# Two layers of gated FFNs, three-branch token mixing and per-layer embedding gates

A Trainium2 kernel in Tile, and a series of changes to it. Each change is traced through the code, then its result is given.

The kernel first runs `Kern` dry to list the weight units in order of use, places the weights in that order, and then emits the real instructions. Each product with a weight unit is made of three float32r matmuls over a high and a low part (`mm3`, `mm_s`); most up-projections and gates use seven block products instead of eight (`s_pair`). Weight units come in on the sync queue, some with an accumulating load on the gpsimd queue, and the vector and scalar engines split them a few units before use. Results land in four two-bank PSUM tiles handed out in turn by `bank` and `ring_bank`. Much of the other work is queued on `self.later` and `self.bg` and emitted by `tick`, once per weight unit, or by `flush`, so the order of emission decides which write each read sees.

## The kernel

This version passes the check below.

~~~python
from collections import deque
import numpy as np
import concourse.bass as bass
import concourse.tile as tile
from concourse import mybir
F32 = mybir.dt.float32
F32R = mybir.dt.float32r
AF = mybir.ActivationFunctionType
ALU = mybir.AluOpType
PSUM = bass.MemoryType.PSUM
P = 128
L = 2
D = 1024
KD = D // P
SEQ = 512
NS = 8
TS = 4
T = SEQ + NS * TS
HT = T // 2
DFF = 2816
NFF = DFF // P
FF_PARTS = (4, 6, 6, 6)
NPLE = 2
G = 4
EPS = 1e-6
WINS = (2, 4, 8, 16)
LB = 15
CB = 2
PCOLS = LB + SEQ
QCOLS = NS * (LB + TS)
CCOLS = CB + SEQ
UC = 512
UT = UC // P
NSLOT = 85
LOADS = 5
USE_MERGE = 51
AHEAD = 5
MAX_AHEAD = 24
EXTRA = 0, 2, 0, 2, 0, 2, 2
N_PLAIN = 4
FF_BG = 3
RMS_AT = 6, 13
RMS_AT0 = 16, 2
TOK0 = T - P
GN_FFN1, GN_MIX, GN_FFN2, GN_PLE = range(4)
PB_GF = L * 4 * KD
PB_CS = PB_GF + KD
PB_CW = PB_CS + L * G
PB_IC = PB_CW + L * 3 * G
PB_N = PB_IC + LB
SI_C = G * NS * CB
SI_N = SI_C + G * NS * LB
SO_CP = 0
SO_CS = SO_CP + G * CB
SO_CN = SO_CS + G * NS * CB
SO_PP = 0
SO_PS = SO_PP + G * LB
SO_PN = SO_PS + G * NS * LB
Z_U, Z_V, Z_B, Z_C, Z_XB, Z_XC, Z_G = 0, 4, 8, 12, 16, 20, 24
PRODUCTS = (("W21", "B11"), ("R3", "T2"), ("W22", "B21"), ("R1", "T1"), ("R2", "T3"), ("R4", "B22"), ("W12", "T4"))
N_WEIGHTS = L * (2 * (D * 2 * DFF + DFF * D) + D * 48 * P + 3 * SEQ * D + G * P * P + 2 * D * D + NPLE * P * D)
def _places(seq):
    places = []
    off = 0
    for i, (kind, spec) in enumerate(seq):
        if kind == "P" or spec[0] == 0:
            u0 = i
            at, off = off, off + P * UC * (1 if kind == "P" else 4)
        places.append((at, u0))
    assert off == N_WEIGHTS
    return places
class Null:
    def __getattr__(self, name):
        return self
    def __call__(self, *a, **k):
        return self
    def __getitem__(self, i):
        return self
NULL = Null()
class Kern:
    def __init__(self, nc, ins, outs, sb, pp, plan=None):
        self.nc, self.ins, self.outs = nc, ins, outs
        self.sb = sb
        self.dry = plan is None
        self.seq, self.use = ([], [0]) if self.dry else plan
        self.used = 0
        self.held = ()
        self.extra = 0
        self.names = 0
        self.free = deque(range(NSLOT))
        self.owner = {}
        self.x = [self.mk([P, T], f"x{i}") for i in range(KD)]
        self.ps = [pp.tile([P, 2, 512], F32, tag=f"ps{i}", name=f"ps{i}") for i in range(4)]
        self.psi = 0
        self.rstd = self.mk([P, T], "rstd")
        self.acc = self.mk([P, T], "acc")
        self.cols = self.mk([P, 40], "cols")
        self.ident = self.mk([P, P], "ident")
        self.ones = self.mk([P, P], "ones")
        self.par = self.mk([P, PB_N], "par")
        self.wst = self.mk([P, G, P], "wst")
        self.wsd = self.mk([P, G, NS * TS], "wsd")
        self.mv = self.mk([P, 5, 8], "mv")
        self.cst = self.mk([P, NS * (CB + TS)], "cst")
        self.cso = self.mk([P, SO_CN], "cso")
        self.u = -1
        self.cur = None
        self.left = 0
        self.n_st = [0, 0, 0, 0]
        self.raw = {}
        self.ops = {}
        self.start = True
        self.later = []
        self.bg = deque()
        self.bg_ticks = 1
        self.bg_credit = 0
        if not self.dry:
            self.places = _places(self.seq)
    def mk(self, shape, name, dt=F32):
        return self.sb.tile(shape, dt, tag=name, name=name)
    def slot(self, dt=F32, shape=(P, T)):
        self.used += 1
        if self.dry:
            self.use[-1] = max(self.use[-1], self.used)
            return NULL, 0
        return self.alloc(dt, shape)
    def alloc(self, dt, shape=(P, T)):
        i = self.free.popleft()
        self.names += 1
        return self.sb.tile(list(shape), dt, tag=f"s{i}", name=f"s{i}_{self.names}"), i
    def drop(self, *slots):
        self.used -= len(slots)
        if not self.dry:
            self.release(slots)
    def release(self, slots):
        self.free.extend(s[1] for s in slots)
    def bank(self, n=2):
        t = [self.ps[(self.psi + i) % 4] for i in range(n)]
        self.psi += n
        return t
    def tick(self):
        due = [f for n, f in self.later if n <= 1]
        self.later = [(n - 1, f) for n, f in self.later if n > 1]
        for f in due:
            f()
        self.bg_credit += len(self.bg) / self.bg_ticks
        self.bg_ticks = max(1, self.bg_ticks - 1)
        while self.bg and self.bg_credit > 0:
            self.bg_credit -= 1
            self.bg.popleft()()
    def background(self, fs, ticks):
        self.bg.extend(fs)
        self.bg_ticks = ticks
        self.bg_credit = 0
    def flush(self):
        while self.bg or self.later:
            while self.bg:
                self.bg.popleft()()
            self.tick()
    def weight(self, u):
        kind, spec = self.seq[u]
        return (PRODUCTS[spec[0]][0] if kind == "S" else ""), *self.places[u]
    def new_raw(self, w, u0, readers):
        t = self.alloc(F32)
        self.raw[w, u0] = [t, readers]
        return t[0][:, :UC]
    def read_raw(self, w, u0):
        return self.raw[w, u0][0][0][:, :UC]
    def done_raw(self, w, u0):
        r = self.raw[w, u0]
        r[1] -= 1
        if r[1] == 0:
            self.release((r[0],))
            del self.raw[w, u0]
    def load(self, u):
        w, at, u0 = self.weight(u)
        dma = self.nc.sync.dma_start
        def src(i=0, n=1):
            return self.ins["wts"][at:at + P * UC * n].rearrange("(p c) -> p c", c=UC * n)[:, i * UC:(i + 1) * UC]
        if w == "":
            dma(out=self.new_raw(w, u0, 1), in_=src())
        elif w in ("W12", "W21", "W22"):
            t = self.new_raw(w, u0, 1 if w == "W12" else 2)
            dma(out=t, in_=src(("W11", "W12", "W21", "W22").index(w), 4))
        if w in ("R3", "R2"):
            w = "R1" if w == "R3" else w
            t = self.new_raw(w, u0, 2 if w == "R1" else 1)
            dma(out=t, in_=src(0, 4))
            self.nc.gpsimd.dma_start(out=t, in_=src(1 if w == "R1" else 2, 4), accum_op=ALU.add)
    def split_add(self, u):
        w, _, u0 = self.weight(u)
        if w in ("R3", "R4"):
            a, b = ("R1", "W21") if w == "R3" else ("R3", "W22")
            self.nc.vector.tensor_add(self.new_raw(w, u0, 2 if w == "R3" else 1), self.read_raw(a, u0), self.read_raw(b, u0))
            self.done_raw(a, u0)
            self.done_raw(b, u0)
    def split_hi(self, u):
        w, _, u0 = self.weight(u)
        self.ops[u] = a, b = self.alloc(F32R), self.alloc(F32R)
        self.nc.scalar.activation(a[0][:, :UC], self.read_raw(w, u0), AF.Copy)
    def split_lo(self, u):
        w, _, u0 = self.weight(u)
        hi, lo = (t[0][:, :UC] for t in self.ops[u])
        self.nc.vector.tensor_sub(lo, self.read_raw(w, u0), hi.bitcast(F32))
        self.done_raw(w, u0)
    def stage(self, i):
        u = self.n_st[i]
        if i and self.n_st[i - 1] <= u:
            self.stage(i - 1)
        (self.load, self.split_add, self.split_hi, self.split_lo)[i](u)
        self.n_st[i] += 1
    def unit(self, entry):
        self.u += 1
        if self.dry:
            self.seq.append(entry)
            self.use.append(self.used)
            return NULL, NULL
        self.release(self.held)
        to = self.u + AHEAD
        for v in range(self.n_st[3], self.n_st[3] + self.extra):
            if to < v <= self.u + MAX_AHEAD and self.fits(v + 1):
                to = v
        for i, d in ((3, 0), (2, 1), (1, 2), (0, 2 + LOADS)):
            while self.n_st[i] <= min(to + d, len(self.seq) - 1):
                self.stage(i)
        self.held = self.ops.pop(self.u)
        return tuple(t[0][:, :UC] for t in self.held)
    def fits(self, v):
        return all(self.use[t + 1] + 2 * (v - t + 1) + LOADS + 4 <= NSLOT for t in range(self.u, min(v + 1, len(self.seq))))
    def take(self, name, l, k, m, n=1):
        if self.left == 0:
            entry = ["P", []] if self.dry else self.seq[self.u + 1]
            self.cur = self.unit(entry)
            self.tick()
            self.left = UT
        assert n <= self.left
        o = UT - self.left
        self.left -= n
        if self.dry:
            self.seq[-1][1].extend((name, l, k, m + i) for i in range(n))
        hi, lo = self.cur
        return hi[:, o * P:(o + n) * P], lo[:, o * P:(o + n) * P]
    def mm3(self, ps, w, xs, first, last):
        wh, wl = w
        xh, xl = xs
        for i, (a, b) in enumerate(((wl, xh), (wh, xh), (wh, xl))):
            for h in range(2):
                bh = b[h] if isinstance(b, tuple) else b[:, h * HT:(h + 1) * HT]
                self.nc.tensor.matmul(ps[:, h, :HT], a, bh,
                                      start=first and i == 0, stop=last and i == 2)
    def gemm(self, outs, kouter=False, hooks=()):
        pst = self.bank(len(outs))
        hooks = dict(hooks)
        n = 0
        if kouter:
            order = [(k, i) for k in range(len(outs[0][3])) for i in range(len(outs))]
        else:
            order = [(k, i) for i, o in enumerate(outs) for k in range(len(o[3]))]
        for k, i in order:
            name, l, m, xs, k0 = outs[i]
            self.mm3(pst[i], self.take(name, l, k0 + k, m), xs[k], k == 0, k == len(xs) - 1)
            n += 1
            if n in hooks:
                hooks[n]()
        return pst
    def mm_s(self, ps, w, xs, q, first, last):
        wh, wl = (a[:, q * P:(q + 1) * P] for a in w)
        xh, xl = xs
        for i, (a, b) in enumerate(((wl, xh), (wh, xh), (wh, xl))):
            self.nc.tensor.matmul(ps, a, b, start=first and i == 0, stop=last and i == 2)
    def s_unit(self, i, name, l, m1, m2):
        assert self.left == 0
        return self.unit(("S", (i, name, l, m1, m2)))
    @staticmethod
    def pv(ps):
        return ps[:, :, :HT]
    @staticmethod
    def v2(ap):
        return ap.rearrange("p (h c) -> p h c", h=2)
    def split_to(self, src, hi, lo, scale=None):
        nc = self.nc
        if scale is None:
            nc.scalar.activation(hi, src, AF.Copy)
            nc.vector.tensor_sub(lo, src, hi.bitcast(F32))
        else:
            nc.scalar.activation(hi, src, AF.Copy, scale=scale)
            nc.vector.scalar_tensor_tensor(lo, src, scale, hi.bitcast(F32), op0=ALU.mult, op1=ALU.subtract)
    def rpair(self):
        return self.slot(F32R), self.slot(F32R)
    def split_new(self, src, scale=None):
        a, b = self.rpair()
        hi, lo = a[0][:, :], b[0][:, :]
        self.split_to(src, hi, lo, scale)
        return (hi, lo), (a, b)
    def gain(self, l, which, m):
        o = (l * 4 + which) * KD + m
        return self.par[:, o:o + 1]
    def sumsq(self, m):
        nc = self.nc
        if m == 0:
            nc.scalar.activation(self.acc[:, :], self.x[m][:, :], AF.Square)
        else:
            s = self.slot()
            nc.scalar.activation(s[0][:, :], self.x[m][:, :], AF.Square)
            nc.vector.tensor_add(self.acc[:, :], self.acc[:, :], s[0][:, :])
            self.drop(s)
    def next_in(self, nxt, ms, gain):
        if gain is not None:
            for i in ms:
                ap, sl = self.split_new(self.x[i][:, :], gain(i))
                nxt[0].append(ap)
                nxt[1].extend(sl)
        for i in ms:
            self.sumsq(i)
    def s_inputs(self, gain, full=False):
        nc = self.nc
        h1, h2 = slice(0, HT), slice(HT, T)
        sets, tiles, sl, zs = [], [], [], []
        def steps(q):
            st = {}
            sets.append({})
            def load():
                st["e"] = [self.slot() for _ in range(2)]
                for i in range(2):
                    m = 2 * q + i
                    nc.vector.scalar_tensor_tensor(st["e"][i][0][:, :], self.x[m][:, :], gain(m), self.rstd[:, :],
                                                   op0=ALU.mult, op1=ALU.mult)
            def own(hi, lo=None):
                sl.extend((hi, lo) if lo else (hi,))
                return hi[0], (lo or hi)[0]
            def hi_b():
                E1, E2 = (e[0] for e in st["e"])
                a, b = own(*self.rpair()), own(*self.rpair())
                if full:
                    st["b"] = [(E1[:, :], a[0][:, :], a[1][:, :])]
                    tiles.append((a[0][:, :], a[1][:, :]))
                else:
                    z = self.slot(F32R)
                    zs.append(z)
                    z = z[0]
                    st["b"] = [(E1[:, h1], a[0][:, h1], a[1][:, h1]), (E1[:, h2], z[:, h1], z[:, h2])]
                    tiles.append(((a[0][:, h1], z[:, h1]), (a[1][:, h1], z[:, h2])))
                st["b"].append((E2[:, :], b[0][:, :], b[1][:, :]))
                tiles.append((b[0][:, :], b[1][:, :]))
                for src, hi, lo in st["b"]:
                    nc.scalar.activation(hi, src, AF.Copy)
                st["a"] = a
                for n, t, h in (("B11", a, h1), ("B21", b, h1), ("B22", b, h2)):
                    sets[q][n] = (t[0][:, h], t[1][:, h])
            def lo_b():
                for src, hi, lo in st["b"]:
                    nc.vector.tensor_sub(lo, src, hi.bitcast(F32))
            def sums():
                A, E = (e[0] for e in st["e"])
                st["t"] = self.slot()
                B = st["t"][0]
                nc.vector.tensor_sub(A[:, h1], A[:, h1], A[:, h2])
                nc.vector.tensor_sub(B[:, h2], A[:, h2], E[:, h2])
                nc.vector.tensor_add(B[:, h1], E[:, h2], A[:, h1])
                nc.vector.tensor_sub(A[:, h2], E[:, h1], B[:, h1])
                self.drop(st["e"][1])
            def hi_t():
                A, B = st["e"][0][0], st["t"][0]
                c = own(*self.rpair())
                if full:
                    d = own(*self.rpair())
                    t1, t4 = ((d[0][:, h], d[1][:, h]) for h in (h1, h2))
                    st["h"] = ((A[:, :], d[0][:, :], d[1][:, :]), (B[:, :], c[0][:, :], c[1][:, :]))
                else:
                    a, d = st["a"], own(self.slot(F32R))
                    t1, t4 = (a[0][:, h2], a[1][:, h2]), (d[0][:, h1], d[1][:, h2])
                    st["h"] = ((A[:, h1], *t1), (B[:, :], c[0][:, :], c[1][:, :]), (A[:, h2], *t4))
                for src, hi, lo in st["h"]:
                    nc.scalar.activation(hi, src, AF.Copy)
                sets[q].update(T1=t1, T2=(c[0][:, h1], c[1][:, h1]), T3=(c[0][:, h2], c[1][:, h2]), T4=t4)
            def lo_t():
                for src, hi, lo in st["h"]:
                    nc.vector.tensor_sub(lo, src, hi.bitcast(F32))
                self.drop(st["e"][0], st["t"])
            return load, hi_b, lo_b, sums, hi_t, lo_t
        fs = [steps(q) for q in range(KD // 2)]
        n = len(fs)
        def order(lo, hi):
            return [fs[d - i + lo][i] for d in range(n + hi - lo) for i in range(lo, hi) if 0 <= d - i + lo < n]
        return sets, tiles, sl, zs, order(0, 3) + order(3, 6)
    def tok0(self, i):
        return i * P if i < 4 else TOK0
    def inv_sqrt(self, v, s, r, t):
        nc = self.nc
        nc.scalar.activation(s, v, AF.Sqrt)
        nc.vector.reciprocal(r, s)
        nc.vector.tensor_mul(t, r, r)
        nc.vector.tensor_mul(t, t, v)
        nc.vector.tensor_scalar(t, t, -0.5, 1.5, op0=ALU.mult, op1=ALU.add)
        nc.vector.tensor_mul(r, r, t)
    def rms_sum(self, ps):
        nc = self.nc
        for i in range(5):
            t0 = self.tok0(i)
            nc.tensor.matmul(ps[:, i:i + 1], self.acc[:, t0:t0 + P], self.ones[:, 0:1], start=True, stop=True)
        v = self.cols[:, 0:5]
        r = self.cols[:, 16:21]
        nc.vector.tensor_scalar(v, ps[:, 0:5], 1.0 / D, EPS, op0=ALU.mult, op1=ALU.add)
        self.inv_sqrt(v, self.cols[:, 8:13], r, self.cols[:, 24:29])
        self.diag = self.slot()
        dg = self.diag[0]
        for i in range(4):
            nc.vector.tensor_scalar_mul(dg[:, i * P:(i + 1) * P], self.ident[:, :], r[:, i:i + 1])
        nc.vector.tensor_scalar_mul(dg[:, SEQ:], self.ident[:, P - NS * TS:], r[:, 4:5])
    def rms_bc(self, ps, pd):
        nc = self.nc
        for i in range(4):
            nc.tensor.matmul(ps[:, i * P:(i + 1) * P], self.ones[:, :], self.diag[0][:, i * P:(i + 1) * P], start=True, stop=True)
        nc.tensor.matmul(pd, self.ones[:, :], self.diag[0][:, SEQ:], start=True, stop=True)
        nc.scalar.activation(self.rstd[:, :SEQ], ps, AF.Copy)
        nc.scalar.activation(self.rstd[:, SEQ:], pd, AF.Copy)
        self.drop(self.diag)
    def rms_hooks(self, then=None):
        st = {}
        start, self.start = self.start, False
        def first():
            st["ps"], = self.bank(1)
            self.rms_sum(st["ps"][:, 0, :])
            if start:
                self.later.append((RMS_AT0[1], second))
        def second():
            self.rms_bc(st["ps"][:, 0, :], st["ps"][:, 1, :NS * TS])
            if then:
                self.background(*then)
        if start:
            return ((RMS_AT0[0], first),)
        return tuple(zip(RMS_AT, (first, second)))
    def scaled(self, ps):
        t = self.slot()
        self.nc.vector.tensor_mul(self.v2(t[0][:, :]), self.pv(ps), self.v2(self.rstd[:, :]))
        return t
    def ring_bank(self):
        n = self.psi
        self.psi += 1
        return self.ps[n % 4][:, n // 4 % 2, :]
    def s_pair(self, name, l, m1, m2, sets, s1, s2):
        nc = self.nc
        h1, h2 = slice(0, HT), slice(HT, T)
        q_ = self.slot()
        q1, V = q_[0][:, h1], q_[0][:, h2]
        a, b = s1[0], s2[0]
        for i, (w, x) in enumerate(PRODUCTS):
            bk = self.ring_bank()[:, :HT]
            wt = self.s_unit(i, name, l, m1, m2)
            for q, xs in enumerate(sets):
                self.mm_s(bk, wt, xs[x], q, q == 0, q == len(sets) - 1)
            if w == "W21":
                nc.scalar.activation(q1, bk, AF.Copy)
            elif w == "R3":
                nc.vector.tensor_sub(V, bk, q1)
            elif w == "W22":
                nc.vector.tensor_add(b[:, h1], bk, q1)
            elif w == "R1":
                b5 = bk
            elif w == "R2":
                nc.vector.tensor_add(a[:, h1], bk, V)
                nc.vector.tensor_sub(V, V, b5)
                nc.vector.tensor_sub(a[:, h2], a[:, h1], b5)
            elif w == "R4":
                nc.vector.tensor_sub(b[:, h2], bk, V)
            else:
                nc.vector.tensor_add(a[:, h1], a[:, h1], bk)
            self.tick()
        self.drop(q_)
    def ff_group(self, up, l, j, xg, plain, hs, hsl, then=None, scaled=True):
        nc = self.nc
        t_, o_ = self.slot(), self.slot()
        t, o = t_[0], o_[0]
        a, b = self.rpair()
        hi, lo = a[0][:, :], b[0][:, :]
        hs.append((hi, lo))
        hsl.extend((a, b))
        def dz():
            nc.scalar.activation(t[:, :], t[:, :], AF.Silu)
        def d1():
            nc.vector.tensor_mul(o[:, :], o[:, :], t[:, :])
        def d2():
            nc.scalar.activation(hi, o[:, :], AF.Copy)
        def d3():
            nc.vector.tensor_sub(lo, o[:, :], hi.bitcast(F32))
            self.drop(t_, o_)
        if plain:
            start = self.start
            pg, pu = self.gemm([(up, l, j, xg, 0), (up, l, NFF + j, xg, 0)], kouter=plain == 1,
                               hooks=self.rms_hooks(then=then) if plain == 1 else ())
            def e0():
                nc.vector.tensor_mul(self.v2(t[:, :]), self.pv(pg), self.v2(self.rstd[:, :]))
            def ez():
                nc.scalar.activation(self.v2(t[:, :]), self.pv(pg), AF.Silu)
            def e1():
                nc.vector.tensor_mul(self.v2(o[:, :]), self.pv(pu), self.v2(t[:, :]))
            def e2():
                nc.vector.tensor_mul(o[:, :], o[:, :], self.rstd[:, :])
            fin = (e0, dz, e1, e2, d2, d3) if not scaled else (ez, e1, d2, d3)
            if start:
                fin = (None,) * (RMS_AT0[1] - 1) + fin
        else:
            self.s_pair(up, l, NFF + j, j, xg, o_, t_)
            fin = (dz, d1, d2, d3)
        self.later += [(1 + i, f) for i, f in enumerate(fin) if f]
    def ffn(self, l, which, xin, gin, gain, tail=None):
        nc = self.nc
        xg, xs = xin
        up, dn = f"w_ffn{which}_up", f"w_ffn{which}_down"
        nxt = ([], [])
        sets, xr, sl, zs, steps = self.s_inputs(gin)
        then = steps, UT * N_PLAIN - FF_BG
        def down(m, hs, hsl, j0, last=False):
            pst = self.gemm([(dn, l, m, hs, j0), (dn, l, m + 1, hs, j0)], kouter=last and m == 0)
            for i in range(2):
                xm = self.v2(self.x[m + i][:, :])
                nc.vector.scalar_tensor_tensor(xm, self.pv(pst[i]), 0.5, xm, op0=ALU.mult, op1=ALU.add)
            if last:
                self.next_in(nxt, (m, m + 1), gain)
                if m == 0 and tail:
                    tail()
            if m == KD - 2:
                self.drop(*hsl)
        todo = deque()
        j0 = 0
        self.extra = EXTRA[0]
        for n in FF_PARTS:
            hs, hsl = [], []
            items = len(todo)
            for i in range(n):
                j = j0 + i
                if j == N_PLAIN:
                    self.flush()
                if xg is not xr and len(xr) == KD:
                    xg = xr
                    self.drop(*xs)
                if j == N_PLAIN:
                    self.drop(*zs)
                if j < N_PLAIN:
                    self.ff_group(up, l, j, xg, 1 + j, hs, hsl, then, xg is xr)
                else:
                    self.ff_group(up, l, j, sets, 0, hs, hsl)
                while len(todo) > items * (n - 1 - i) // n:
                    down(*todo.popleft())
            todo.extend((m, hs, hsl, j0) for m in range(0, KD, 2))
            j0 += n
        self.flush()
        self.drop(*sl)
        self.extra = EXTRA[1]
        while todo:
            down(*todo.popleft(), last=True)
        return nxt
    def layer_consts(self, l):
        nc = self.nc
        q = nc.gpsimd
        q.dma_start(out=self.wst[:, :, :], in_=self.ins["wst"][l])
        q.dma_start(out=self.wsd[:, :, :], in_=self.ins["wsd"][l])
        q.affine_select(self.wst[:, :, :], self.wst[:, :, :], pattern=[[0, G], [1, P]],
                        compare_op=ALU.is_ge, fill=0.0, base=0, channel_multiplier=-1)
        q.affine_select(self.wsd[:, :, :], self.wsd[:, :, :], pattern=[[0, G], [1, NS * TS]],
                        compare_op=ALU.is_ge, fill=0.0, base=P - NS * TS, channel_multiplier=-1)
        wsd4 = self.wsd[:, :, :].rearrange("p g (n t) -> p g n t", t=TS)
        q.affine_select(wsd4, wsd4, pattern=[[0, G], [-TS, NS], [0, TS]],
                        compare_op=ALU.is_ge, fill=0.0, base=-(P - NS * TS), channel_multiplier=1)
    @staticmethod
    def nt(ap, t):
        return ap.rearrange("p (n t) -> p n t", t=t)
    def to_seq(self, ps, buf, sbuf, lb, scale=True):
        nc = self.nc
        r = self.rstd
        n1 = SEQ - HT
        sv = self.nt(sbuf, lb + TS)
        parts = ((buf[:, lb:lb + HT], ps[:, 0, :HT], r[:, :HT]),
                 (buf[:, lb + HT:lb + SEQ], ps[:, 1, :n1], r[:, HT:SEQ]),
                 (sv[:, :, lb:], self.nt(ps[:, 1, n1:HT], TS), self.nt(r[:, SEQ:], TS)))
        for o, i, f in parts:
            if scale:
                nc.vector.tensor_mul(o, i, f)
            else:
                nc.scalar.activation(o, i, AF.Copy)
        return sv
    def mix(self, l, xin, gin, gain):
        nc = self.nc
        xg, xs = xin
        st_in = self.slot()
        nc.gpsimd.dma_start(out=st_in[0][:, :SI_N], in_=self.ins["st_in"][l])
        sets, xr, sl, _, steps = self.s_inputs(gin, True)
        def W(z):
            return ("w_in", l, z, xg, 0)
        def W2(z):
            return ("w_in", l, z, xr, 0)
        def pair(z1, z2):
            s1, s2 = self.slot(), self.slot()
            self.s_pair("w_in", l, z1, z2, sets, s1, s2)
            return s1, s2
        yb, yb_s, conv = [], [], {}
        def conv_in(j, c_, x_):
            c, x = c_[0], x_[0]
            sv = self.nt(self.cst[:, :], CB + TS)
            nc.vector.memset(x[:, :CB], 0.0)
            nc.vector.tensor_mul(x[:, CB:CCOLS], x[:, CB:CCOLS], c[:, :SEQ])
            nc.vector.tensor_mul(sv[:, :, CB:], sv[:, :, CB:], self.nt(c[:, SEQ:T], TS))
            o = j * NS * CB
            nc.scalar.activation(self.cso[:, SO_CP + j * CB:SO_CP + (j + 1) * CB], x[:, CCOLS - CB:CCOLS], AF.Copy)
            o = SO_CS + j * NS * CB
            nc.scalar.activation(self.nt(self.cso[:, o:o + NS * CB], CB), sv[:, :, TS:], AF.Copy)
            ys = self.nt(c[:, SEQ:T], TS)
            for k in range(3):
                o = PB_CW + (l * 3 + k) * G + j
                wk = self.par[:, o:o + 1]
                if k == 0:
                    nc.scalar.activation(c[:, :SEQ], x[:, 0:SEQ], AF.Copy, scale=wk)
                    nc.scalar.activation(ys, sv[:, :, 0:TS], AF.Copy, scale=wk)
                else:
                    nc.vector.scalar_tensor_tensor(c[:, :SEQ], x[:, k:k + SEQ], wk, c[:, :SEQ], op0=ALU.mult, op1=ALU.add)
                    nc.vector.scalar_tensor_tensor(ys, sv[:, :, k:k + TS], wk, ys, op0=ALU.mult, op1=ALU.add)
            self.drop(x_)
            conv[j] = c_
        def conv_x(j, ps):
            x_ = self.slot()
            sv = self.to_seq(ps, x_[0], self.cst[:, :], CB)
            o = j * NS * CB
            nc.scalar.activation(sv[:, :, :CB], self.nt(st_in[0][:, o:o + NS * CB], CB), AF.Copy)
            return x_
        def gate_b(j, ps):
            b_ = self.slot()
            b = b_[0]
            nc.vector.tensor_mul(self.v2(b[:, :]), self.pv(ps), self.v2(conv[j][0][:, :]))
            ap, sl = self.split_new(b[:, :])
            yb.append(ap)
            yb_s.extend(sl)
            self.drop(b_, conv.pop(j))
        self.extra = EXTRA[2]
        pc, px = self.gemm([W(Z_C), W(Z_XB)], kouter=True, hooks=self.rms_hooks(then=(steps, 24)))
        conv_in(0, self.scaled(pc), conv_x(0, px))
        for j in range(1, G):
            pc1, = self.gemm([W(Z_C + j)])
            c_ = self.scaled(pc1)
            px1, = self.gemm([W(Z_XB + j)])
            conv_in(j, c_, conv_x(j, px1))
        assert len(xr) == KD
        self.drop(*xs)
        def row(name):
            t = self.slot()
            nc.gpsimd.dma_start(out=t[0][:, :SEQ], in_=self.ins[name][l:l + 1, :].partition_broadcast(P))
            return t
        rows = [row("a_ln_g"), row("a_ln_b")]
        vslots = self.bank(3)
        vb = [vslots[i // 2][:, i % 2, :] for i in range(5)]
        self.extra = EXTRA[3]
        for k in range(KD):
            wh, wl = self.take("w_in", l, k, Z_V, 4)
            xh, xl = xr[k]
            for i in range(5):
                t0 = self.tok0(i)
                for q, (a, b) in enumerate(((xh, wl), (xh, wh), (xl, wh))):
                    nc.tensor.matmul(vb[i], a[:, t0:t0 + P], b, start=(k == 0 and q == 0), stop=(k == KD - 1 and q == 2))
        vs = [self.slot() for _ in range(5)]
        vt = [s[0] for s in vs]
        mv = self.mv
        def v_in(i):
            nc.scalar.activation(vt[i][:, :SEQ], vb[i], AF.Gelu_apprx_tanh)
            nc.vector.bn_stats(mv[:, i, 2:8], vt[i][:, :SEQ])
            nc.vector.bn_aggr(mv[:, i, 0:2], mv[:, i, 2:8])
        def v_stat():
            cv = mv[:, :, 2]
            nc.vector.tensor_scalar_add(cv, mv[:, :, 1], EPS)
            self.inv_sqrt(cv, mv[:, :, 3], mv[:, :, 4], mv[:, :, 5])
        def v_norm(i):
            t = vt[i][:, :SEQ]
            nc.vector.tensor_scalar(t, t, mv[:, i, 0:1], mv[:, i, 4:5], op0=ALU.subtract, op1=ALU.mult)
            nc.vector.tensor_mul(t, t, rows[0][0][:, :SEQ])
        def v_bias(i):
            t = vt[i][:, :SEQ]
            nc.vector.tensor_add(t, t, rows[1][0][:, :SEQ])
            if i == 4:
                nc.gpsimd.dma_start(out=self.outs["cv"][l], in_=vt[4][P - NS * TS:, :SEQ])
                self.drop(rows[0], rows[1])
        for i in range(5):
            v_in(i)
        for j in range(G):
            pb, = self.gemm([W2(Z_B + j)])
            gate_b(j, pb)
        macc, merged, merged_s = [], [], []
        def merge(m):
            a, b = self.rpair()
            hi, lo, src = a[0][:, :], b[0][:, :], macc[m][0][:, :]
            merged.append((hi, lo))
            merged_s.extend((a, b))
            def fin():
                nc.vector.tensor_sub(lo, src, hi.bitcast(F32))
                self.drop(macc[m])
            self.later += [(1, lambda: nc.scalar.activation(hi, src, AF.Copy)), (2, fin)]
        def branch(br, ys, wn, mid=None):
            for m in range(0, KD, 2):
                ts = pair(Z_G + br * KD + m, Z_G + br * KD + m + 1)
                for t_ in ts:
                    nc.scalar.activation(t_[0][:, :], t_[0][:, :], AF.Sigmoid)
                if m == 0 and mid:
                    mid()
                for i, t_ in enumerate(ts):
                    t = t_[0]
                    py, = self.gemm([(wn, l, m + i, ys, 0)])
                    nc.vector.tensor_mul(self.v2(t[:, :]), self.pv(py), self.v2(t[:, :]))
                    if len(macc) < KD:
                        macc.append(t_)
                        continue
                    mc = macc[m + i][0]
                    nc.vector.tensor_add(mc[:, :], mc[:, :], t[:, :])
                    self.drop(t_)
                    if br == 0 and self.used < USE_MERGE and len(merged) == m + i:
                        merge(m + i)
        def conv_done():
            nc.gpsimd.dma_start(out=self.outs["co"][l], in_=self.cso[:, :])
        self.flush()
        self.background([v_stat] + [lambda i=i, f=f: f(i) for i in range(5) for f in (v_norm, v_bias)], 30)
        self.extra = EXTRA[4]
        branch(1, yb, "b_out", conv_done)
        self.drop(*yb_s)
        pooled, pooled_s = {}, {}
        st_po = self.slot()
        po = st_po[0]
        def pool_in(j, ps, st):
            st["sl"] = [self.slot() for _ in range(4)]
            buf, sm = st["sl"][0][0], st["sl"][3][0]
            nc.vector.memset(buf[:, :LB], 0.0)
            sv = st["sv"] = self.to_seq(ps, buf, sm[:, :QCOLS], LB, False)
            o = SI_C + j * NS * LB
            nc.scalar.activation(sv[:, :, :LB], self.nt(st_in[0][:, o:o + NS * LB], LB), AF.Copy)
            nc.scalar.activation(po[:, SO_PP + j * LB:SO_PP + (j + 1) * LB], buf[:, PCOLS - LB:PCOLS], AF.Copy)
            o = SO_PS + j * NS * LB
            nc.scalar.activation(self.nt(po[:, o:o + NS * LB], LB), sv[:, :, TS:], AF.Copy)
        def pool_mean(j, st):
            win = WINS[j]
            buf, ta, tb, sm = (t[0] for t in st["sl"])
            cur, scur = buf, sm[:, :QCOLS]
            w = 1
            tmp = [(ta, sm[:, QCOLS:2 * QCOLS]), (tb, sm[:, 2 * QCOLS:3 * QCOLS])]
            while w < win:
                nx, snx = tmp[0]
                tmp.reverse()
                nc.vector.tensor_add(nx[:, 2 * w - 1:PCOLS], cur[:, 2 * w - 1:PCOLS], cur[:, w - 1:PCOLS - w])
                nc.vector.tensor_add(snx[:, 2 * w - 1:QCOLS], scur[:, 2 * w - 1:QCOLS], scur[:, w - 1:QCOLS - w])
                cur, scur = nx, snx
                w *= 2
            out = st["out"] = tmp[0][0]
            cs = self.nt(scur, LB + TS)
            nc.vector.scalar_tensor_tensor(out[:, :SEQ], cur[:, LB:PCOLS], 1.0 / win, buf[:, LB:PCOLS],
                                           op0=ALU.mult, op1=ALU.subtract)
            nc.vector.scalar_tensor_tensor(self.nt(out[:, SEQ:T], TS), cs[:, :, LB:], 1.0 / win,
                                           st["sv"][:, :, LB:], op0=ALU.mult, op1=ALU.subtract)
            h = win - 1
            nc.vector.tensor_mul(out[:, :h], cur[:, LB:LB + h], self.par[:, PB_IC:PB_IC + h])
            nc.vector.tensor_sub(out[:, :h], out[:, :h], buf[:, LB:LB + h])
            st["o"] = next(t for t in st["sl"] if t[0] is out)
            self.drop(*(t for t in st["sl"] if t is not st["o"]))
        def pool_out(j, st):
            ap, ps_ = self.split_new(st["out"][:, :])
            pooled[j] = ap
            pooled_s[j] = ps_
            self.drop(st["o"])
            if len(pooled) == G:
                nc.gpsimd.dma_start(out=self.outs["po"][l], in_=po[:, :SO_PN])
                self.drop(st_po, st_in)
        yc, yc_s = [], []
        def c_mix():
            for j in range(G):
                pc, = self.gemm([("c_w", l, 0, [pooled[j]], j)])
                t_ = self.slot()
                o = PB_CS + l * G + j
                nc.vector.tensor_scalar_mul(self.v2(t_[0][:, :]), self.pv(pc), self.par[:, o:o + 1])
                self.drop(*pooled_s[j])
                ap, sl = self.split_new(t_[0][:, :])
                yc.append(ap)
                yc_s.extend(sl)
                self.drop(t_)
        for j in (3, 2, 1, 0):
            st = {}
            pj, = self.gemm([W2(Z_XC + j)])
            pool_in(j, pj, st)
            self.background([lambda j=j, st=st: pool_mean(j, st), lambda j=j, st=st: pool_out(j, st)], 3)
        self.flush()
        branch(2, yc, "c_out", c_mix)
        self.drop(*yc_s)
        ya, ya_s = [], []
        us = []
        def spatial(g):
            pm, = self.bank(1)
            gc = slice(g * P, (g + 1) * P)
            for n in range(4):
                nc.tensor.matmul(pm[:, 0, n * P:(n + 1) * P], vt[n][:, gc], self.wst[:, g, :], start=True, stop=True)
            s0 = P - NS * TS
            nc.tensor.matmul(pm[:, 1, :NS * TS], vt[4][s0:, gc], self.wsd[s0:, g, :], start=True, stop=True)
            t_ = self.slot()
            t = t_[0]
            bs = rows[0][0][:, gc]
            nc.vector.tensor_add(self.nt(t[:, :SEQ], P), self.nt(pm[:, 0, :], P), bs.unsqueeze(1).to_broadcast([P, 4, P]))
            nc.vector.tensor_add(self.nt(t[:, SEQ:T], TS), self.nt(pm[:, 1, :NS * TS], TS),
                                 bs[:, :TS].unsqueeze(1).to_broadcast([P, NS, TS]))
            nc.vector.tensor_mul(t[:, :], t[:, :], us[g][0][:, :])
            self.drop(us[g])
            ap, sl = self.split_new(t[:, :])
            ya.append(ap)
            ya_s.extend(sl)
            self.drop(t_)
            if g == G - 1:
                self.drop(rows[0], *vs)
                if l + 1 < L:
                    self.layer_consts(l + 1)
        self.flush()
        rows[:] = [row("a_bs")]
        for j in range(G):
            pu, = self.gemm([W2(Z_U + j)])
            t_ = self.slot()
            nc.scalar.activation(self.v2(t_[0][:, :]), self.pv(pu), AF.Gelu_apprx_tanh)
            us.append(t_)
            if j:
                spatial(j - 1)
        branch(0, ya, "a_out", lambda: spatial(G - 1))
        self.drop(*ya_s)
        self.drop(*sl)
        for m in range(len(merged), KD):
            merge(m)
        self.flush()
        nxt = ([], [])
        self.extra = EXTRA[5]
        for m in range(0, KD, 2):
            pst = self.gemm([("w_o", l, m, merged, 0), ("w_o", l, m + 1, merged, 0)], kouter=(m == 0))
            for i in range(2):
                xm = self.x[m + i]
                nc.vector.tensor_add(self.v2(xm[:, :]), self.pv(pst[i]), self.v2(xm[:, :]))
            self.next_in(nxt, (m, m + 1), gain)
        self.drop(*merged_s)
        return nxt
    def ple_inputs(self, l):
        nc = self.nc
        self.pp_in = ([], [])
        for k in range(NPLE):
            t = self.slot()
            nc.gpsimd.dma_start(out=t[0][:, :], in_=self.ins["pT"][l, k])
            ap, sl = self.split_new(t[0][:, :])
            self.pp_in[0].append(ap)
            self.pp_in[1].extend(sl)
            self.drop(t)
    def ple(self, l, xin, gain):
        nc = self.nc
        xg, xs = xin
        pp, pp_s = self.pp_in
        nxt = ([], [])
        def gate(m, ps):
            t_ = self.scaled(ps)
            nc.scalar.activation(t_[0][:, :], t_[0][:, :], AF.Sigmoid)
            return t_
        def proj(m, t_):
            py, = self.gemm([("w_ple_proj", l, m, pp, 0)])
            t = t_[0]
            nc.vector.tensor_mul(self.v2(t[:, :]), self.pv(py), self.v2(t[:, :]))
            nc.vector.tensor_add(self.x[m][:, :], self.x[m][:, :], t[:, :])
            self.drop(t_)
            self.next_in(nxt, (m,), gain)
        def W(m):
            return ("w_ple_gate", l, m, xg, 0)
        self.extra = EXTRA[6]
        p0, p1 = self.gemm([W(0), W(1)], kouter=True, hooks=self.rms_hooks())
        p2, = self.gemm([W(2)])
        self.flush()
        ts = [gate(m, ps) for m, ps in ((0, p0), (1, p1), (2, p2))]
        for m in range(3):
            proj(m, ts[m])
        for m in range(3, KD):
            ps, = self.gemm([W(m)])
            proj(m, gate(m, ps))
        self.drop(*xs)
        self.drop(*pp_s)
        return nxt
    def run(self):
        nc = self.nc
        nc.gpsimd.memset(self.ones[:, :], 1.0)
        nc.gpsimd.affine_select(self.ident[:, :], self.ones[:, :], pattern=[[1, P]], compare_op=ALU.is_equal,
                                fill=0.0, base=0, channel_multiplier=-1)
        def gain(l, which):
            return lambda m: self.gain(l, which, m)
        nc.scalar.dma_start(out=self.par[:, :], in_=self.ins["par"])
        for k in range(KD):
            (nc.scalar if k % 2 else nc.sync).dma_start(out=self.x[k][:, :], in_=self.ins["xT"][k])
            if k % 2 == 0 and not self.dry:
                self.stage(0)
        xg = ([], [])
        for k in range(KD):
            ap, sl = self.split_new(self.x[k][:, :], self.gain(0, GN_FFN1, k))
            xg[0].append(ap)
            xg[1].extend(sl)
            if k < 4 and not self.dry:
                self.stage(3)
            if k:
                self.sumsq(k - 1)
        self.sumsq(KD - 1)
        self.background([lambda: self.layer_consts(0)], 3)
        for l in range(L):
            xg = self.ffn(l, 1, xg, gain(l, GN_FFN1), gain(l, GN_MIX))
            xg = self.mix(l, xg, gain(l, GN_MIX), gain(l, GN_FFN2))
            xg = self.ffn(l, 2, xg, gain(l, GN_FFN2), gain(l, GN_PLE), lambda: self.ple_inputs(l))
            xg = self.ple(l, xg, gain(l + 1, GN_FFN1) if l + 1 < L else None)
        for _, f in self.rms_hooks():
            f()
        self.flush()
        for m in range(KD):
            t = self.slot()
            nc.vector.scalar_tensor_tensor(t[0][:, :], self.x[m][:, :], self.par[:, PB_GF + m:PB_GF + m + 1],
                                           self.rstd[:, :], op0=ALU.mult, op1=ALU.mult)
            (nc.scalar if m % 2 else nc.sync).dma_start(out=self.outs["yT"][m], in_=t[0][:, :])
            self.drop(t)
def _plan():
    k = Kern(NULL, NULL, NULL, NULL, NULL)
    k.run()
    return k.seq, k.use
def _layout(inputs, seq):
    a = {k: np.asarray(v) for k, v in inputs.items()}
    f32 = np.float32
    def block(name, l, k, m):
        if name == "c_w":
            return a[name][l, k + m]
        return a[name][l, k * P:(k + 1) * P, m * P:(m + 1) * P]
    parts = []
    for kind, spec in seq:
        if kind == "P":
            part = [block(*s) for s in spec]
        elif spec[0] == 0:
            _, name, l, m1, m2 = spec
            part = [block(name, l, 2 * q + i, m) for m in (m1, m2) for i in range(2) for q in range(KD // 2)]
        else:
            continue
        parts.append(np.concatenate(part, 1).ravel())
    wts = np.concatenate(parts)
    tok = np.concatenate([a["x_prompt"].reshape(SEQ, D), a["x_sample"].reshape(NS * TS, D)], 0)
    xT = np.ascontiguousarray(tok.T).reshape(KD, P, T)
    p = np.concatenate([a["p_prompt"].reshape(L, SEQ, -1), a["p_sample"].reshape(L, NS * TS, -1)], 1)
    pT = np.ascontiguousarray(p.transpose(0, 2, 1)).reshape(L, NPLE, P, T)
    gn = np.stack([a["g_ffn1"], a["g_mix"], a["g_ffn2"], a["g_ple"]], 1)
    par = np.concatenate([
        gn.reshape(L * 4 * KD, P).T,
        a["g_final"].reshape(KD, P).T,
        a["c_scale"].reshape(L * G, P).T,
        a["b_conv"].reshape(L * 3 * G, P).T,
        np.tile((1.0 / np.arange(1, LB + 1)).astype(f32), (P, 1)),
    ], 1)
    sc = a["state_conv"].reshape(L, NS, CB, G, P).transpose(0, 4, 3, 1, 2).reshape(L, P, -1)
    sp = a["state_pool"].reshape(L, NS, LB, G, P).transpose(0, 4, 3, 1, 2).reshape(L, P, -1)
    ws = a["a_ws"]
    wst = ws.transpose(0, 3, 1, 2)
    wsd = np.tile(ws[:, :, :TS, :TS].transpose(0, 3, 1, 2), (1, P // TS, 1, NS))
    c = np.ascontiguousarray
    return {
        "wts": wts, "xT": xT, "pT": pT, "par": c(par), "st_in": c(np.concatenate([sc, sp], 2)),
        "wst": c(wst), "wsd": c(wsd), "a_ln_g": c(a["a_ln_g"]), "a_ln_b": c(a["a_ln_b"]),
        "a_bs": c(a["a_bs"].reshape(L, -1)),
    }
_IN = {
    "wts": (N_WEIGHTS,), "xT": (KD, P, T), "pT": (L, NPLE, P, T), "par": (P, PB_N), "st_in": (L, P, SI_N),
    "wst": (L, P, G, P), "wsd": (L, P, G, NS * TS), "a_ln_g": (L, SEQ), "a_ln_b": (L, SEQ), "a_bs": (L, SEQ),
}
_OUT = {"yT": (KD, P, T), "co": (L, P, SO_CN), "po": (L, P, SO_PN), "cv": (L, NS * TS, SEQ)}
def kernel(**inputs):
    import concourse.bacc as bacc
    from concourse.bass_utils import run_bass_kernel_spmd
    plan = _plan()
    nc = bacc.Bacc("TRN2", target_bir_lowering=False, num_devices=1)
    ins = {n: nc.dram_tensor(f"in_{n}", s, F32, kind="ExternalInput").ap() for n, s in _IN.items()}
    outs = {n: nc.dram_tensor(f"out_{n}", s, F32, kind="ExternalOutput").ap() for n, s in _OUT.items()}
    with tile.TileContext(nc) as tc:
        with tc.tile_pool(name="sb", bufs=1) as sb, tc.tile_pool(name="pp", bufs=1, space=PSUM) as pp:
            with tc.manual_schedule():
                Kern(nc, ins, outs, sb, pp, plan).run()
    arrays = {f"in_{n}": v for n, v in _layout(inputs, plan[0]).items()}
    r = run_bass_kernel_spmd(nc, [arrays], core_ids=[0]).results[0]
    y = r["out_yT"].reshape(D, T).T
    co, po = r["out_co"], r["out_po"]
    def state(st, o, b, t):
        s = st[:, :, o:o + G * b * t].reshape(L, P, G, b, t)
        return np.ascontiguousarray(s.transpose(0, 3, 4, 2, 1)).reshape(L, b, t, G * P)
    return (
        np.ascontiguousarray(y[:SEQ]).reshape(1, SEQ, D),
        np.ascontiguousarray(y[SEQ:]).reshape(NS, TS, D),
        state(co, SO_CP, 1, CB), state(co, SO_CS, NS, CB), state(po, SO_PP, 1, LB), state(po, SO_PS, NS, LB),
        r["out_cv"].reshape(L, NS, TS, SEQ),
    )
~~~

## The check

Each version is built for the chip and then run in the instruction-level simulator with its race detector on. The run must end, and the outputs must be finite and agree with the reference within bounds. A version can fail by a data race (a PSUM bank conflict among them), a semaphore race, a deadlock, NaN or inf, wrong values, a read of memory that it has not written, or a refusal by the build. The simulator fills memory that was never written with NaN and refuses most reads of bytes that still belong to an earlier tile. Tile gives a tile its slot at its first write; tiles of one tag take their slots in the order in which the code first writes them, while other ready work may be reordered; a deadlock over slots is found when the kernel is built.

## Change 1, to the kernel above

~~~diff
--- before.py
+++ after.py
@@ -553,8 +553,8 @@
     def layer_consts(self, l):
         nc = self.nc
         q = nc.gpsimd
-        q.dma_start(out=self.wst[:, :, :], in_=self.ins["wst"][l])
-        q.dma_start(out=self.wsd[:, :, :], in_=self.ins["wsd"][l])
+        nc.sync.dma_start(out=self.wst[:, :, :], in_=self.ins["wst"][l])
+        nc.sync.dma_start(out=self.wsd[:, :, :], in_=self.ins["wsd"][l])
         q.affine_select(self.wst[:, :, :], self.wst[:, :, :], pattern=[[0, G], [1, P]],
                         compare_op=ALU.is_ge, fill=0.0, base=0, channel_multiplier=-1)
         q.affine_select(self.wsd[:, :, :], self.wsd[:, :, :], pattern=[[0, G], [1, NS * TS]],
~~~

The change issues the two layer_consts loads, into wst and wsd, from the sync queue instead of the gpsimd queue; the affine_select calls stay on gpsimd. Two things are to be checked: whether each affine_select starts only after its load has landed, and whether the second layer's loads wait for the spatial matmuls without holding back weight loads those matmuls need.

In `layer_consts` each `dma_start` into `self.wst` or `self.wsd` is printed before the `q.affine_select` that reads and rewrites the same tile. The framework derives that dependency from the bytes accessed, not from the queue, and gpsimd waits on the load's semaphore. The Trainium skill's page "DMA: Bandwidth & Descriptors" states that the full count of 16 means all data has landed, for hardware and software descriptor generation alike. Both loads are plain F32 copies, which the sync queue may issue. The first place holds.

`layer_consts(l + 1)` stands at the end of `spatial(G - 1)`, after 16 matmuls that read `wst` and 4 that read `wsd`, so its loads wait for those 20. The wait sits on the sync queue, ahead of weight loads emitted later.

The 20 matmuls take `vt`, `wst` and `wsd`, and no weight unit. Every gemm emitted before them got its operands from `unit`, which runs `stage(0)` through its own unit before returning. Those loads are therefore ahead on the sync queue. Each wait points to an earlier line, so no circle can close.

Verdict: it passes the check.

Result: the version passed the check.

## Change 2, on top of change 1

~~~diff
--- before.py
+++ after.py
@@ -37,10 +37,10 @@
 AHEAD = 5
 MAX_AHEAD = 24
 EXTRA = 0, 2, 0, 2, 0, 2, 2
-N_PLAIN = 4
-FF_BG = 3
+N_PLAIN = 5, 4
+FF_BG = 4
 RMS_AT = 6, 13
-RMS_AT0 = 16, 2
+RMS_AT0 = 7, 1
 TOK0 = T - P
 GN_FFN1, GN_MIX, GN_FFN2, GN_PLE = range(4)
 PB_GF = L * 4 * KD
@@ -428,7 +428,8 @@
             if then:
                 self.background(*then)
         if start:
-            return ((RMS_AT0[0], first),)
+            self.later.append((RMS_AT0[0], first))
+            return ()
         return tuple(zip(RMS_AT, (first, second)))
     def scaled(self, ps):
         t = self.slot()
@@ -498,7 +499,7 @@
                 nc.vector.tensor_mul(o[:, :], o[:, :], self.rstd[:, :])
             fin = (e0, dz, e1, e2, d2, d3) if not scaled else (ez, e1, d2, d3)
             if start:
-                fin = (None,) * (RMS_AT0[1] - 1) + fin
+                fin = (None,) * (sum(RMS_AT0) - 4) + fin
         else:
             self.s_pair(up, l, NFF + j, j, xg, o_, t_)
             fin = (dz, d1, d2, d3)
@@ -509,7 +510,8 @@
         up, dn = f"w_ffn{which}_up", f"w_ffn{which}_down"
         nxt = ([], [])
         sets, xr, sl, zs, steps = self.s_inputs(gin)
-        then = steps, UT * N_PLAIN - FF_BG
+        plain = N_PLAIN[0 if self.start else 1]
+        then = steps, UT * plain - FF_BG - (sum(RMS_AT0) - 4 if self.start else 0)
         def down(m, hs, hsl, j0, last=False):
             pst = self.gemm([(dn, l, m, hs, j0), (dn, l, m + 1, hs, j0)], kouter=last and m == 0)
             for i in range(2):
@@ -529,14 +531,14 @@
             items = len(todo)
             for i in range(n):
                 j = j0 + i
-                if j == N_PLAIN:
+                if j == plain:
                     self.flush()
                 if xg is not xr and len(xr) == KD:
                     xg = xr
                     self.drop(*xs)
-                if j == N_PLAIN:
+                if j == plain:
                     self.drop(*zs)
-                if j < N_PLAIN:
+                if j < plain:
                     self.ff_group(up, l, j, xg, 1 + j, hs, hsl, then, xg is xr)
                 else:
                     self.ff_group(up, l, j, sets, 0, hs, hsl)
@@ -780,10 +782,18 @@
             pool_in(j, pj, st)
             self.background([lambda j=j, st=st: pool_mean(j, st), lambda j=j, st=st: pool_out(j, st)], 3)
         self.flush()
-        branch(2, yc, "c_out", c_mix)
+        us = []
+        def u_in(j):
+            pu, = self.gemm([W2(Z_U + j)])
+            t_ = self.slot()
+            nc.scalar.activation(self.v2(t_[0][:, :]), self.pv(pu), AF.Gelu_apprx_tanh)
+            us.append(t_)
+        def c_mid():
+            c_mix()
+            u_in(0)
+        branch(2, yc, "c_out", c_mid)
         self.drop(*yc_s)
         ya, ya_s = [], []
-        us = []
         def spatial(g):
             pm, = self.bank(1)
             gc = slice(g * P, (g + 1) * P)
@@ -810,11 +820,8 @@
         self.flush()
         rows[:] = [row("a_bs")]
         for j in range(G):
-            pu, = self.gemm([W2(Z_U + j)])
-            t_ = self.slot()
-            nc.scalar.activation(self.v2(t_[0][:, :]), self.pv(pu), AF.Gelu_apprx_tanh)
-            us.append(t_)
             if j:
+                u_in(j)
                 spatial(j - 1)
         branch(0, ya, "a_out", lambda: spatial(G - 1))
         self.drop(*ya_s)
@@ -882,19 +889,17 @@
             return lambda m: self.gain(l, which, m)
         nc.scalar.dma_start(out=self.par[:, :], in_=self.ins["par"])
         for k in range(KD):
+            if k in (0, 3, 5, 7) and not self.dry:
+                self.stage(0)
             (nc.scalar if k % 2 else nc.sync).dma_start(out=self.x[k][:, :], in_=self.ins["xT"][k])
-            if k % 2 == 0 and not self.dry:
-                self.stage(0)
         xg = ([], [])
         for k in range(KD):
+            if k % 2 == 0 and not self.dry:
+                self.stage(3)
             ap, sl = self.split_new(self.x[k][:, :], self.gain(0, GN_FFN1, k))
             xg[0].append(ap)
             xg[1].extend(sl)
-            if k < 4 and not self.dry:
-                self.stage(3)
-            if k:
-                self.sumsq(k - 1)
-        self.sumsq(KD - 1)
+        self.later += [(1 + k // 2, lambda k=k: self.sumsq(k)) for k in range(KD)]
         self.background([lambda: self.layer_consts(0)], 3)
         for l in range(L):
             xg = self.ffn(l, 1, xg, gain(l, GN_FFN1), gain(l, GN_MIX))
~~~

The change makes five groups plain in the first FFN, times the first RMS sum by ticks, delays that group's epilogue, defers sumsq, reorders initial staging and moves u_in(0) into c_mid. Two things are to be checked: whether second writes rstd before e0 reads it, and whether pg and pu are read before first or a later gemm takes their ps tiles.

`first` is queued with count 7 before group 0's gemm, and it appends `second` with count 1, so they run on ticks 7 and 8. The deferred `sumsq` calls use ticks 1 to 4, so `acc` is complete. Group 0's gemm takes 4 ticks, and four `None` entries give `e0` count 5, hence tick 9. `rms_bc` writes `rstd` on tick 8, one tick before `e0`. That place holds.

`bank` deals tiles by `psi % 4`. Group 0 gets `ps[0]` for `pg` and `ps[1]` for `pu`; group 1 gets `ps[2]` and `ps[3]`, leaving `psi` at 4. Tick 7 falls inside group 1, so `self.bank(1)` in `first` returns `ps[0]`. On tick 8 `rms_bc` writes 512 columns of its first half and 32 of its second.

On tick 9 `e0` reads `ps[:, :, :HT]`, `HT` = 272, and for tokens 0 to 303 finds broadcast `rstd` in place of the gate product. Group 2 gets `ps[1]` and fills it after ticks 9 and 10, so `e1` on tick 11 reads group 2's gate as `pu`. All bytes are written and ordered; group 0's `hi` and `lo` are wrong, and `down` spreads them into every `x[m]`.

Verdict: it gives wrong values.

Result: the version gave wrong values.

~~~text
output 0 (1, 512, 1024): relative error 1.904e-01 (under 2e-2 is asked for); farthest at (0, 32, 311): 1.0749762058258057 for -0.11852134764194489
output 1 (8, 4, 1024): relative error 1.677e-01 (under 2e-2 is asked for); farthest at (5, 1, 47): -1.1291759014129639 for -0.2292204201221466
output 2 (2, 1, 2, 512): relative error 1.864e-01 (under 2e-2 is asked for); farthest at (1, 0, 1, 303): -1.1086241006851196 for -2.327726364135742
output 3 (2, 8, 2, 512): relative error 1.511e-01 (under 2e-2 is asked for); farthest at (1, 5, 0, 382): 1.420976161956787 for 2.568830966949463
output 4 (2, 1, 15, 512): relative error 1.238e-01 (under 2e-2 is asked for); farthest at (1, 0, 7, 296): 1.2137705087661743 for 0.5936497449874878
[cut]
~~~

## Change 3, to the kernel above

~~~diff
--- before.py
+++ after.py
@@ -882,19 +882,17 @@
             return lambda m: self.gain(l, which, m)
         nc.scalar.dma_start(out=self.par[:, :], in_=self.ins["par"])
         for k in range(KD):
+            if k in (0, 3, 5, 7) and not self.dry:
+                self.stage(0)
             (nc.scalar if k % 2 else nc.sync).dma_start(out=self.x[k][:, :], in_=self.ins["xT"][k])
-            if k % 2 == 0 and not self.dry:
-                self.stage(0)
         xg = ([], [])
         for k in range(KD):
+            if k % 2 == 0 and not self.dry:
+                self.stage(3)
             ap, sl = self.split_new(self.x[k][:, :], self.gain(0, GN_FFN1, k))
             xg[0].append(ap)
             xg[1].extend(sl)
-            if k < 4 and not self.dry:
-                self.stage(3)
-            if k:
-                self.sumsq(k - 1)
-        self.sumsq(KD - 1)
+        self.later += [(1 + k // 2, lambda k=k: self.sumsq(k)) for k in range(KD)]
         self.background([lambda: self.layer_consts(0)], 3)
         for l in range(L):
             xg = self.ffn(l, 1, xg, gain(l, GN_FFN1), gain(l, GN_MIX))
~~~

The change moves the opening stage(0) calls ahead of selected x loads, spreads the stage(3) calls over even k, and queues the initial sumsq calls on self.later, two per tick. Two things are to be checked: whether acc holds the squares of all KD tiles when rms_sum reads it, and whether every weight unit is still loaded and split before unit pops its ops.

The new line queues `sumsq(k)` with count `1 + k // 2`: tiles 0 and 1 on tick 1, 2 and 3 on tick 2, 4 and 5 on tick 3, 6 and 7 on tick 4. List order puts k = 0, which overwrites `acc`, ahead of the additions, and `k=k` binds each index. Group 0's gemm ticks before its mm3 calls 1, 5, 9 and 13, and `first` is a hook at n = 16. All 8 squares are thus emitted before `rms_sum` reads `acc`. No `down` changes an `x` tile before group 4. The first place holds.

Four `stage(0)` calls, at k = 0, 3, 5 and 7, load units 0 to 3. Four `stage(3)` calls, at k = 0, 2, 4 and 6, each first run `stage(2)` and `stage(1)` for a unit that lacks them, so `n_st` becomes [4, 4, 4, 4].

`unit` itself then loops `while self.n_st[i] <= min(to + d, len(self.seq) - 1)` with `to` at least `self.u + AHEAD`. For unit 0 that completes splits 0 to 5 and loads 0 to 12 before `self.ops.pop(self.u)`. No pop depends on where the opening calls stand, so the second place holds.

Verdict: it passes the check.

Result: the version passed the check.

## Change 4, on top of change 3

~~~diff
--- before.py
+++ after.py
@@ -37,10 +37,10 @@
 AHEAD = 5
 MAX_AHEAD = 24
 EXTRA = 0, 2, 0, 2, 0, 2, 2
-N_PLAIN = 4
+N_PLAIN = 5, 4
 FF_BG = 3
 RMS_AT = 6, 13
-RMS_AT0 = 16, 2
+RMS_AT0 = 7, 1
 TOK0 = T - P
 GN_FFN1, GN_MIX, GN_FFN2, GN_PLE = range(4)
 PB_GF = L * 4 * KD
@@ -428,7 +428,8 @@
             if then:
                 self.background(*then)
         if start:
-            return ((RMS_AT0[0], first),)
+            self.later.append((RMS_AT0[0], first))
+            return ()
         return tuple(zip(RMS_AT, (first, second)))
     def scaled(self, ps):
         t = self.slot()
@@ -498,7 +499,7 @@
                 nc.vector.tensor_mul(o[:, :], o[:, :], self.rstd[:, :])
             fin = (e0, dz, e1, e2, d2, d3) if not scaled else (ez, e1, d2, d3)
             if start:
-                fin = (None,) * (RMS_AT0[1] - 1) + fin
+                fin = (None,) * (sum(RMS_AT0) - 5) + fin
         else:
             self.s_pair(up, l, NFF + j, j, xg, o_, t_)
             fin = (dz, d1, d2, d3)
@@ -509,7 +510,8 @@
         up, dn = f"w_ffn{which}_up", f"w_ffn{which}_down"
         nxt = ([], [])
         sets, xr, sl, zs, steps = self.s_inputs(gin)
-        then = steps, UT * N_PLAIN - FF_BG
+        plain = N_PLAIN[0 if self.start else 1]
+        then = steps, UT * plain - FF_BG - (sum(RMS_AT0) - 4 if self.start else 0)
         def down(m, hs, hsl, j0, last=False):
             pst = self.gemm([(dn, l, m, hs, j0), (dn, l, m + 1, hs, j0)], kouter=last and m == 0)
             for i in range(2):
@@ -529,14 +531,14 @@
             items = len(todo)
             for i in range(n):
                 j = j0 + i
-                if j == N_PLAIN:
+                if j == plain:
                     self.flush()
                 if xg is not xr and len(xr) == KD:
                     xg = xr
                     self.drop(*xs)
-                if j == N_PLAIN:
+                if j == plain:
                     self.drop(*zs)
-                if j < N_PLAIN:
+                if j < plain:
                     self.ff_group(up, l, j, xg, 1 + j, hs, hsl, then, xg is xr)
                 else:
                     self.ff_group(up, l, j, sets, 0, hs, hsl)
@@ -553,8 +555,8 @@
     def layer_consts(self, l):
         nc = self.nc
         q = nc.gpsimd
-        q.dma_start(out=self.wst[:, :, :], in_=self.ins["wst"][l])
-        q.dma_start(out=self.wsd[:, :, :], in_=self.ins["wsd"][l])
+        nc.sync.dma_start(out=self.wst[:, :, :], in_=self.ins["wst"][l])
+        nc.sync.dma_start(out=self.wsd[:, :, :], in_=self.ins["wsd"][l])
         q.affine_select(self.wst[:, :, :], self.wst[:, :, :], pattern=[[0, G], [1, P]],
                         compare_op=ALU.is_ge, fill=0.0, base=0, channel_multiplier=-1)
         q.affine_select(self.wsd[:, :, :], self.wsd[:, :, :], pattern=[[0, G], [1, NS * TS]],
@@ -780,10 +782,18 @@
             pool_in(j, pj, st)
             self.background([lambda j=j, st=st: pool_mean(j, st), lambda j=j, st=st: pool_out(j, st)], 3)
         self.flush()
-        branch(2, yc, "c_out", c_mix)
+        us = []
+        def u_in(j):
+            pu, = self.gemm([W2(Z_U + j)])
+            t_ = self.slot()
+            nc.scalar.activation(self.v2(t_[0][:, :]), self.pv(pu), AF.Gelu_apprx_tanh)
+            us.append(t_)
+        def c_mid():
+            c_mix()
+            u_in(0)
+        branch(2, yc, "c_out", c_mid)
         self.drop(*yc_s)
         ya, ya_s = [], []
-        us = []
         def spatial(g):
             pm, = self.bank(1)
             gc = slice(g * P, (g + 1) * P)
@@ -810,11 +820,8 @@
         self.flush()
         rows[:] = [row("a_bs")]
         for j in range(G):
-            pu, = self.gemm([W2(Z_U + j)])
-            t_ = self.slot()
-            nc.scalar.activation(self.v2(t_[0][:, :]), self.pv(pu), AF.Gelu_apprx_tanh)
-            us.append(t_)
             if j:
+                u_in(j)
                 spatial(j - 1)
         branch(0, ya, "a_out", lambda: spatial(G - 1))
         self.drop(*ya_s)
@@ -865,11 +872,11 @@
         p2, = self.gemm([W(2)])
         self.flush()
         ts = [gate(m, ps) for m, ps in ((0, p0), (1, p1), (2, p2))]
-        for m in range(3):
+        for m in range(KD):
+            if len(ts) < min(m + 2, KD):
+                ps, = self.gemm([W(m + 1)])
+                ts.append(gate(m + 1, ps))
             proj(m, ts[m])
-        for m in range(3, KD):
-            ps, = self.gemm([W(m)])
-            proj(m, gate(m, ps))
         self.drop(*xs)
         self.drop(*pp_s)
         return nxt
~~~

The change makes five groups plain in the first FFN, times the first RMS sum by ticks, delays that group's epilogue, loads wst and wsd from sync, moves u_in(0) into c_mid and interleaves ple. Two things are to be checked: whether pg and pu are read before their ps tiles are taken again, and whether second writes rstd before e0 reads it.

`bank` deals tiles by `psi % 4`: group 0 gets `ps[0]` and `ps[1]` for `pg` and `pu`, group 1 gets `ps[2]` and `ps[3]`. `first`, queued with count 7, runs on tick 7 inside group 1, and its `bank(1)` returns `ps[0]`. Group 0's gemm takes 4 ticks and three `None` entries follow, so `e0` has count 4 and runs on tick 8, after `rms_sum` wrote columns 0 to 4 of `pg`. `e1` runs on tick 10, and group 2 writes `ps[1]` after tick 9. Both tiles are read too late, which spoils values.

`second` writes `rstd` through `rms_bc`, its only writer. On tick 7 `tick` rebuilds `self.later` with `e0` already at count 1, and only then calls `first`, which appends `second`, also with count 1, behind it.

On tick 8 both are due, and `for f in due` follows list order: `e0` is emitted first, `second` afterwards. `e0`'s `tensor_mul` reads `self.rstd` with no write before it. That read of unwritten memory stops the program at `e0`, before any output exists to be compared.

Verdict: it reads memory that it has not written, or goes out of bounds.

Result: the version read memory that it had not written, or went out of bounds.

~~~text
RuntimeError: Attempt to read data for sbuf tensor rstd_75 (id: 14) accessed memory that's uninitialized
~~~

## Change 5, on top of change 3

~~~diff
--- before.py
+++ after.py
@@ -37,10 +37,10 @@
 AHEAD = 5
 MAX_AHEAD = 24
 EXTRA = 0, 2, 0, 2, 0, 2, 2
-N_PLAIN = 4
-FF_BG = 3
+N_PLAIN = 5, 4
+FF_BG = 4
 RMS_AT = 6, 13
-RMS_AT0 = 16, 2
+RMS_AT0 = 7, 1
 TOK0 = T - P
 GN_FFN1, GN_MIX, GN_FFN2, GN_PLE = range(4)
 PB_GF = L * 4 * KD
@@ -498,7 +498,14 @@
                 nc.vector.tensor_mul(o[:, :], o[:, :], self.rstd[:, :])
             fin = (e0, dz, e1, e2, d2, d3) if not scaled else (ez, e1, d2, d3)
             if start:
-                fin = (None,) * (RMS_AT0[1] - 1) + fin
+                def s0():
+                    nc.scalar.activation(self.v2(t[:, :]), self.pv(pg), AF.Copy)
+                    nc.scalar.activation(self.v2(o[:, :]), self.pv(pu), AF.Copy)
+                def s1():
+                    nc.vector.tensor_mul(t[:, :], t[:, :], self.rstd[:, :])
+                def s2():
+                    nc.vector.tensor_mul(o[:, :], o[:, :], t[:, :])
+                fin = (s0,) + (None,) * (sum(RMS_AT0) - 5) + (s1, dz, s2, e2, d2, d3)
         else:
             self.s_pair(up, l, NFF + j, j, xg, o_, t_)
             fin = (dz, d1, d2, d3)
@@ -509,7 +516,8 @@
         up, dn = f"w_ffn{which}_up", f"w_ffn{which}_down"
         nxt = ([], [])
         sets, xr, sl, zs, steps = self.s_inputs(gin)
-        then = steps, UT * N_PLAIN - FF_BG
+        plain = N_PLAIN[0 if self.start else 1]
+        then = steps, UT * plain - FF_BG - (sum(RMS_AT0) - 4 if self.start else 0)
         def down(m, hs, hsl, j0, last=False):
             pst = self.gemm([(dn, l, m, hs, j0), (dn, l, m + 1, hs, j0)], kouter=last and m == 0)
             for i in range(2):
@@ -529,18 +537,18 @@
             items = len(todo)
             for i in range(n):
                 j = j0 + i
-                if j == N_PLAIN:
+                if j == plain:
                     self.flush()
                 if xg is not xr and len(xr) == KD:
                     xg = xr
                     self.drop(*xs)
-                if j == N_PLAIN:
+                if j == plain:
                     self.drop(*zs)
-                if j < N_PLAIN:
+                if j < plain:
                     self.ff_group(up, l, j, xg, 1 + j, hs, hsl, then, xg is xr)
                 else:
                     self.ff_group(up, l, j, sets, 0, hs, hsl)
-                while len(todo) > items * (n - 1 - i) // n:
+                while j >= plain and len(todo) > items * (n - 1 - i) // n:
                     down(*todo.popleft())
             todo.extend((m, hs, hsl, j0) for m in range(0, KD, 2))
             j0 += n
@@ -553,8 +561,8 @@
     def layer_consts(self, l):
         nc = self.nc
         q = nc.gpsimd
-        q.dma_start(out=self.wst[:, :, :], in_=self.ins["wst"][l])
-        q.dma_start(out=self.wsd[:, :, :], in_=self.ins["wsd"][l])
+        nc.sync.dma_start(out=self.wst[:, :, :], in_=self.ins["wst"][l])
+        nc.sync.dma_start(out=self.wsd[:, :, :], in_=self.ins["wsd"][l])
         q.affine_select(self.wst[:, :, :], self.wst[:, :, :], pattern=[[0, G], [1, P]],
                         compare_op=ALU.is_ge, fill=0.0, base=0, channel_multiplier=-1)
         q.affine_select(self.wsd[:, :, :], self.wsd[:, :, :], pattern=[[0, G], [1, NS * TS]],
@@ -780,10 +788,18 @@
             pool_in(j, pj, st)
             self.background([lambda j=j, st=st: pool_mean(j, st), lambda j=j, st=st: pool_out(j, st)], 3)
         self.flush()
-        branch(2, yc, "c_out", c_mix)
+        us = []
+        def u_in(j):
+            pu, = self.gemm([W2(Z_U + j)])
+            t_ = self.slot()
+            nc.scalar.activation(self.v2(t_[0][:, :]), self.pv(pu), AF.Gelu_apprx_tanh)
+            us.append(t_)
+        def c_mid():
+            c_mix()
+            u_in(0)
+        branch(2, yc, "c_out", c_mid)
         self.drop(*yc_s)
         ya, ya_s = [], []
-        us = []
         def spatial(g):
             pm, = self.bank(1)
             gc = slice(g * P, (g + 1) * P)
@@ -810,11 +826,8 @@
         self.flush()
         rows[:] = [row("a_bs")]
         for j in range(G):
-            pu, = self.gemm([W2(Z_U + j)])
-            t_ = self.slot()
-            nc.scalar.activation(self.v2(t_[0][:, :]), self.pv(pu), AF.Gelu_apprx_tanh)
-            us.append(t_)
             if j:
+                u_in(j)
                 spatial(j - 1)
         branch(0, ya, "a_out", lambda: spatial(G - 1))
         self.drop(*ya_s)
~~~

The change makes five groups plain in the first FFN, sets RMS_AT0 to 7, 1, copies the first group's products out through s0, postpones down calls, loads wst and wsd from sync and moves u_in(0) into c_mid. Two things are to be checked: whether s0 reads pg and pu before their ps tiles are rewritten, and whether acc is complete when rms_sum reads it.

Group 0 gets `ps[0]` and `ps[1]`; `first`, called inside its gemm, takes `ps[2]`; group 1 gets `ps[3]` and `ps[0]`. `s0` has count 1 and is queued after tick 4, so it runs on tick 5. Group 1 is not `kouter`: its first 8 mm3 calls go to `ps[3]` after ticks 5 and 6, and `ps[0]` is first rewritten after tick 7. `ps[1]` goes to group 2, after tick 9. `s0` copies both products out in time, so that place holds.

`rms_hooks` still returns `((RMS_AT0[0], first),)`, so the 7 counts mm3 calls, not ticks. The gemm ticks before calls 1, 5, 9 and 13; at n = 7 two ticks have passed. The deferred `sumsq` calls run two per tick, so `acc` then holds the squares of tiles 0 to 3 only; tiles 4 to 7 follow on ticks 3 and 4.

`rms_sum` therefore sums 512 of 1024 features yet multiplies by `1.0 / D`. `second` has count 1 and writes this oversized `rstd` on tick 3. All memory read is written, but every group of the first FFN, and each of its `load` steps, scales by it.

Verdict: it gives wrong values.

Result: the version gave wrong values.

~~~text
output 0 (1, 512, 1024): relative error 5.304e-01 (under 2e-2 is asked for); farthest at (0, 353, 70): 0.5264258980751038 for -2.268263339996338
output 1 (8, 4, 1024): relative error 4.985e-01 (under 2e-2 is asked for); farthest at (1, 3, 973): -1.458020806312561 for 0.7175450325012207
output 2 (2, 1, 2, 512): relative error 5.176e-01 (under 2e-2 is asked for); farthest at (1, 0, 1, 467): -6.379927635192871 for -3.14793062210083
output 3 (2, 8, 2, 512): relative error 5.094e-01 (under 2e-2 is asked for); farthest at (1, 5, 1, 463): 1.8956516981124878 for -1.6842275857925415
output 4 (2, 1, 15, 512): relative error 3.661e-01 (under 2e-2 is asked for); farthest at (1, 0, 7, 91): 3.8249776363372803 for 1.9275740385055542
[cut]
~~~
